# A change to a kernel

A Trainium2 kernel in raw Bass. Each change is traced through the code before it is run; then its result is given, and at the end why.

## The inputs

From the reference program:

~~~python
D_MODEL = 1024
BATCH = 1
SEQ = 512
DEPTH = 1
N_GROUPS = 4
GROUP_WIDTH = D_MODEL // N_GROUPS
HEAD_DIM = 64
GROUP_HEADS = GROUP_WIDTH // HEAD_DIM
CONV_CH = GROUP_WIDTH
CONV_WIDTH = 3
NSA_HEADS = GROUP_HEADS
CMP_LEN = 32
CMP_STRIDE = 16
SLC_LEN = 64
N_SLC = 16
WINDOW = 512
CMP_HIDDEN = GROUP_WIDTH
MLA_HEADS = GROUP_HEADS
Q_LORA = 3 * GROUP_WIDTH // 4
KV_LORA = GROUP_WIDTH // 2
NOPE_DIM = HEAD_DIM
ROPE_DIM = HEAD_DIM // 2
V_DIM = HEAD_DIM
ROPE_THETA = 10000.0
SB_HEADS = GROUP_HEADS
N_BUCKETS = 32
MAX_DISTANCE = 128
D_FF = 4 * D_MODEL
Q_BLOCK = 128
EPS = 1e-6
A_SIZES = [CONV_CH] * 3
NSA_SIZES = [NSA_HEADS * HEAD_DIM] + [HEAD_DIM] * 6 + [3 * NSA_HEADS]
MLA_SIZES = [Q_LORA, KV_LORA, ROPE_DIM]
SB_SIZES = [SB_HEADS * HEAD_DIM] * 3
IN_SIZES = A_SIZES + NSA_SIZES + MLA_SIZES + SB_SIZES
IN_COLS = sum(IN_SIZES)
f32 = jnp.float32
DEPTH_2 = 2
N_MIXERS = 2
CONV_WIDTH_2 = 31
HGRN_HEADS = 8
HGRN_DK = D_MODEL // HGRN_HEADS
CHUNK = 64
def setup_inputs(seed=0):
    out = dict(first_inputs(seed))
    for name, value in second_inputs(seed + 1).items():
        if name != "x":
            out[name + "_2"] = value
    return out
def setup_inputs(seed=0):
    import zlib
    import numpy as np
    out = dict(_drawn_inputs(seed))
    spreads = {}
    factors = {'conv_b': 6.911,
     'nsa_q_norm': 8.0,
     'nsa_k_norm': 8.0,
     'mla_q_a_norm': 7.399,
     'mla_kv_norm': 5.377,
     'mla_q_norm': 8.0,
     'mla_k_norm': 7.435,
     'out_norm_w': 3.776,
     'norm2_w': 3.689,
     'norm1_g_2': 6.578,
     'norm2_g_2': 9.257,
     'ada_b_2': 4.506,
     'conv_dw_b_2': 64.0,
     'conv_ln_g_2': 64.0,
     'conv_ln_b_2': 200.0,
     'hgrn_lb_logits_2': 8.0,
     'hgrn_gn_g_2': 26.929}
    for name, (base, spread) in spreads.items():
        noise = np.random.default_rng([zlib.crc32(name.encode()), seed]).standard_normal(out[name].shape)
        drawn = base * np.exp(spread * noise) if base else spread * noise
        out[name] = __import__('jax').numpy.asarray(drawn.astype(out[name].dtype))
    for name, factor in factors.items():
        out[name] = (out[name] * factor).astype(out[name].dtype)
    return out
~~~

## The kernel

This version passes the check below. Parts that the changes do not touch are left out, as marked.

~~~python
import math
from contextlib import ExitStack
import numpy as np
import concourse.bass as bass
from concourse import mybir
F32 = mybir.dt.float32
F32R = mybir.dt.float32r
I32 = mybir.dt.int32
BF16 = mybir.dt.bfloat16
ALU = mybir.AluOpType
ACT = mybir.ActivationFunctionType
AXX = mybir.AxisListType.X
# ... lines 13 to 20 left out
NRAW = 4
# ... lines 22 to 49 left out
            out += [("up", 4 * (g + 1) + q) for q in range(1, 4)]
    return out
# ... lines 52 to 58 stand in the diff
        for s in FFN_STEPS:
            out.append((name + "1", s[1]) if s[0] == "up" else (name + "2", 4 * s[1] + s[2]))
# ... lines 61 to 69 left out
def interleave(*tasks):
    live = [[list(steps), n, 0] for steps, n in tasks]
    out = []
    while live:
        x = min(live, key=lambda v: (v[2] + 1) / v[1])
        x[2] += 1
        if x[0]:
            out += x[0].pop(0)
        else:
            live.remove(x)
    return out
def wide(v, *dims):
    return bass.AP(v.tensor, v.offset, [list(v.ap[0])] + [list(d) for d in dims])
class Engine:
    def __init__(self, e, own):
        self.e, self.own, self.n, self.met = e, own, 0, {}
        self.table, self.rough = None, False
    def wait_ge(self, sem, value):
        if value > self.met.get(id(sem), 0):
            self.e.wait_ge(sem, value)
            self.met[id(sem)] = value
    def did(self, ins):
        ins.then_inc(self.own, 1)
        self.n += 1
        return self.n
    def settle(self):
        self.wait_ge(self.own, self.n)
# ... lines 97 to 103 left out
    def act(self, out, in_, func, **kw):
        self.load_table(func)
        return self.e.activation(out, in_, func, **kw)
class Names:
    pass
class Banks:
# ... lines 110 to 113 left out
        self.of = {}
        self.mm = 0
    def claim(self, key, b, readers=1, told=True):
        assert key not in self.of
        before = self.emptied[b]
        self.used[b] += told
        self.emptied[b] += readers
        self.of[key] = (b, self.used[b], self.emptied[b])
# ... lines 122 to 125 left out
    def bank(self, key):
        return self.of[key][0]
    def full(self, key):
        b, n, _ = self.of[key]
        return self.full_[b], n
    def evac(self, key):
        b, _, n = self.of[key]
# ... lines 133 to 155 stand in the diff
                turn.append(("co", CO_TURNS[j]))
            turn.append(("av", j))
            if j - 1 in CO_TURNS:
                turn += [("coy", CO_TURNS[j - 1]), ("gsq", 0, CO_TURNS[j - 1])]
        out.append(turn)
    return out
def behind(turns, *more):
    for at, step in more:
        turns[at].append(step)
    return turns
def mix_steps():
# ... lines 167 to 171 left out
    one = chunk(10) + chunk(11) + chunk(12) + chunk(3) + chunk(4) + chunk(5) + chunk(13) + chunk(6) + chunk(7)
    one = behind(one, (0, ("bias",)), *((4 * n + 1, ("tok", c)) for n, c in ((4, 3), (5, 4), (6, 5))),
                 *((4 * n + 2, ("toke", c)) for n, c in ((4, 3), (5, 4), (6, 5))))
    two = behind(chunk(8) + chunk(9) + [[], []], (2, ("tok", 14)), (3, ("toke", 14)), (6, ("t8add",)))
    three = chunk(15) + behind(chunk(16), *((q, ("cmp", 0, q)) for q in range(4)))
    three += behind(chunk(17), (1, ("hid", 0)), (2, ("cmpt", 0)), (3, ("hd", 0)))
# ... lines 178 to 203 stand in the diff
        self.k = k
        self.s, self.p, self.u = k % 2, k % 3, k % 4
        self.kind = "mla" if k < 16 else "sb" if k < 32 else "nsa"
# ... lines 207 to 213 left out
def hgrn_steps():
# ... lines 215 to 218 left out
    def merged(h, more):
        turns, steps, held = project(h, 3) + project(h + 1, 0, 1, 2), [], [("g", h, 2)]
        for step, n in zip([None] + scores(h) + [("ns", h)], (4, 1, 4, 3, 3, 3, 3, 3, 3, 2, 2, 1, 0)):
            steps.append(([step] if step else []) + held)
            held = []
            for _ in range(n):
                steps.append(turns.pop(0))
                _, g, w, q = steps[-1][0]
# ... lines 227 to 231 left out
    more = {4: [[("scs", 4)]] + [[("sc", g), ("scy", g)] for g in range(4)],
            6: [[x] for h in range(3) for x in (("part", h), ("low", h))]}
# ... lines 234 to 248 left out
RS = {n: i + 1 for i, n in enumerate((
    "sc0", "sc4", "y7"))}
# ... lines 251 to 257 stand in the diff
def head_parts(P, h):
    return (P.H.ph[:, h, :], P.H.pl[:, h, :]) if h < 3 else (P.hh[:, h, :], P.hl[:, h, :])
class Program:
    pass
def allocate(nc, ctx, a):
    P = Program()
    P.nc, P.a = nc, a
    def sb(name, shape, dt=F32, where=ctx):
        return where.enter_context(nc.sbuf_tensor(name, shape, dt))
    def sem(name):
        return ctx.enter_context(nc.semaphore(name))
    P.PS = [ctx.enter_context(nc.psum_tensor(f"ps{i}", [128, 512], F32)) for i in range(8)]
    P.own = {n: sem("own_" + n) for n in ("pe", "act", "dve", "sp")}
    Z = P.Z = Names()
    Z.full, Z.evac = [sem(f"full{b}") for b in range(8)], [sem(f"evac{b}") for b in range(8)]
    P.banks = Banks(Z.full, Z.evac)
    Z.x, Z.con, Z.mla, Z.nsin, Z.oh, Z.sc, Z.sc2, Z.mask = (sem(n) for n in (
        "x_in", "con_in", "mla_in", "ns_in", "oh_in", "scr_out", "scr_in", "mask_in"))
    Z.vec, Z.w0, Z.fold = sem("vec_in"), sem("first_low_half"), sem("x_block_folded")
    Z.xb = [sem(f"x_block{c}") for c in range(KC)]
    Z.cond_in = [sem(f"cond_in{i}") for i in range(2)]
    Z.ring = [sem(f"ring{i}") for i in range(NRAW)]
    Z.out = sem("stored")
    Z.whi, Z.wlo, Z.ada, Z.mod, Z.cw1, Z.cond = (sem(n) for n in (
        "w_hi", "w_lo", "ada_col", "mod", "cw1_used", "cond"))
    Z.sq, Z.acc, Z.rs, Z.xn, Z.hh, Z.hl = (sem(n) for n in ("sq", "acc", "rs", "xn", "hh", "hl"))
    Z.sqr, Z.fh, Z.fl = (sem(n) for n in ("hid", "hid_hi", "hid_lo"))
    (Z.kr, Z.sqm, Z.bsum, Z.inv, Z.lat, Z.rot, Z.qr, Z.rq, Z.sb, Z.kk, Z.t8, Z.zeros, Z.bl, Z.pa, Z.pd, Z.lg, Z.hs,
# ... lines 286 to 292 stand in the diff
    Z.two = sem("c_last_two")
    (Z.vw, Z.hw, Z.qsig, Z.f, Z.w, Z.gsig, Z.ds, Z.up, Z.os, Z.ns, Z.y7, Z.lbd, Z.lb, Z.sw) = (sem("h_" + n) for n in (
        "values_half", "hout_used", "qsig", "f", "w", "gsig", "ds", "up", "os", "ns", "y7", "lbd", "lb", "sw"))
    Z.lows = sem("h_low_placed")
    Z.xo, Z.eps, Z.pad, Z.i32 = sem("x_out"), sem("eps"), sem("padding"), sem("i32_in")
    Z.seed, Z.root, Z.pick = sem("seed"), sem("root"), sem("pick")
    P.xT = sb("xT", [128, KC, S])
    P.hh = sb("hh", [128, KC, S], F32R)
    P.hl = sb("hl", [128, KC, S], F32R)
    P.raw = [sb(f"raw{i}", [128, KC, QC]) for i in range(NRAW)]
    P.WH = [sb(f"wh{i}", [128, KC, QC], F32R) for i in range(NSPLIT)]
    P.WL = [sb(f"wl{i}", [128, KC, QC], F32R) for i in range(NSPLIT)]
    P.vec = sb("vec", [128, NVEC])
    P.con = sb("con", [128, 384])
    P.few = sb("few", [128, 8])
    P.epst, P.pick = P.few[:, 0:1], P.few[:, 4:8]
    P.mod = sb("mod", [128, 96])
    P.ag = sb("ag", [128, 32])
    P.R = sb("R", [128, S])
    P.fold = [P.R[:, 128 * i:128 * i + 128] for i in range(3)]
    P.ident, P.ones, P.bd = P.con[:, 0:128], P.con[:, 128:256], P.con[:, 256:384]
    P.sq = [sb(f"nrm_sq{i}", [128, S]) for i in range(2)]
    P.acc = sb("nrm_acc", [128, S])
    M = P.M = Names()
    with ExitStack() as ph:
        M.y = sb("my", [128, 4, 768], where=ph)
        M.vtok = sb("mvt", [128, 4, 384], where=ph)
        M.vml = sb("mvm", [128, 4, 256], where=ph)
        M.L = [sb(f"mL{i}", [128, S], where=ph) for i in range(2)]
        M.P = [sb(f"mP{i}", [128, S], where=ph) for i in range(2)] + [P.acc]
        M.PT = [sb(f"mPT{i}", [128, S], where=ph) for i in range(2)]
        M.st1 = sb("mst", [128, 16], where=ph)
        M.tA, M.tB = P.sq
        M.sqT = [sb(f"msq{i}", [128, S], where=ph) for i in range(2)]
        M.T8 = sb("mT8", [128, 4, S], where=ph)
        M.qn = [sb(f"mqn{i}", [128, S], where=ph) for i in range(2)]
        M.ks = [sb(f"mks{i}", [128, S], where=ph) for i in range(2)]
        M.kw = [sb(f"mkw{i}", [128, S], where=ph) for i in range(2)]
        M.kc2 = [sb(f"mkc{i}", [128, S], where=ph) for i in range(2)]
        M.G = sb("mG", [128, 4, 12], where=ph)
        M.rel = sb("mrel", [32, 4], where=ph)
# ... lines 334 to 342 stand in the diff
        M.rq = sb("mrq", [128, 2, 16], where=ph)
        M.g96 = sb("mg96", [128, 1], where=ph)
        X = P.xT
        M.cs = X[:, 0:2, :].rearrange("p a b -> p (a b)")
        M.cos, M.sin = M.cs[:, 0:S], M.cs[:, S:2 * S]
        M.wq = X[:, 2:4, :]
        M.wkv = X[:, 4, :]
        M.skT = [X[:, 4 + h, :] for h in range(4)]
        M.cq = [X[:, 5, :], X[:, 6, :]]
        M.kv = X[:, 7, :]
        Xf = X[:, 0:3, :].rearrange("p a b -> p (a b)")
        M.C = [Xf[:, 0:S + 1], Xf[:, S + 1:2 * S + 2]]
        M.SQ = [M.tA, M.P[0], M.P[1], M.L[1]]
        M.kraw = M.L[0]
        M.rot = M.PT
        M.stage = M.sqT[0]
        M.junk = M.tB[:, 0:256]
        M.yf = M.y[:, :, :].rearrange("p a b -> p (a b)")
        M.oh = [M.yf[0:32, 512:1024], M.yf[0:32, 1536:1664]]
        M.swp = M.yf[64:96, 2304:2336]
        M.i32 = M.yf[:, 2432:2464]
        M.t8 = M.T8[0:4, 0:2, :].rearrange("p a b -> p (a b)")
        qf = M.qh[:, :, :].rearrange("p a b -> p (a b)")
        kf = M.kh[:, :, :].rearrange("p a b -> p (a b)")
        M.bl = [qf[:, 496 * x:496 * x + 496].rearrange("p (a b) -> p a b", a=16) for x in range(2)]
        M.PcT = qf[:, 992:1504]
        M.Lc, M.Ok, M.Pc = (kf[:, 512 * x:512 * x + 512].rearrange("p (a b) -> p a b", a=16) for x in range(3))
        M.hid = kf[:, 512:768]
        M.va, M.vb = kf[:, 1536:2048], qf[:, 1504:2018]
        M.ya = M.kc2
    P.scr = nc.dram_tensor("scr", [4, 640], F32).ap()
    P.F = {}
# ... lines 375 to 395 left out
        C.two = sb("ctwo", [128, S], where=ph)
        C.sq = [C.sg[0], P.sq[0], P.sq[1], C.sg[1]]
    H = P.H = Names()
    with ExitStack() as ph:
        H.y = sb("hy", [128, 8, S], where=ph)
        H.msk = sb("hmsk", [128, 5, 32], I32, ph)
        H.own = sb("hown", [128, 128], I32, ph)
        H.low = sb("hlow", [128, 4, 32], where=ph)
        H.W = [sb(f"hW{i}", [128, 4, S], where=ph) for i in range(2)]
        H.WB = sb("hWB", [128, 2, S], where=ph)
        H.F = [sb(f"hF{i}", [128, 2, S], where=ph) for i in range(2)]
        H.T = sb("hT", [128, 2, S], where=ph)
        H.qs = [sb(f"hq{i}", [128, S], where=ph) for i in range(2)]
        H.sg = [sb(f"hs{i}", [128, S], where=ph) for i in range(2)]
        H.tmp = sb("htmp", [128, S], where=ph)
        H.kk = sb("hkk", [128, S], where=ph)
        H.AT = sb("hA", [128, 4, S], where=ph)
        H.ph = sb("hph", [128, 3, S], F32R, ph)
        H.pl = sb("hpl", [128, 3, S], F32R, ph)
        H.lb = sb("hlb", [128, 8], where=ph)
        H.omlb = sb("homlb", [128, 8], where=ph)
    P.slabs = slab_list()
    P.index = {s: n for n, s in enumerate(P.slabs)}
    P.split_order = [n for n, s in enumerate(P.slabs) if s[0] in SPLIT_KINDS]
    P.split_pos = {n: p for p, n in enumerate(P.split_order)}
    P.spent = {}
    P.early = {name: P.split_pos[P.index[slab]] + 1 for name, slab in FIRST.items()}
# ... lines 423 to 432 left out
def agcol(P, L, w, c):
    o = 16 * L + 8 * w + c
# ... lines 435 to 441 stand in the diff
def diag(x):
    return wide(x[:, 0:1, 0:128], [S + 128, 4], [1, 128])
K1, Q1, K2, Q2 = range(4)
# ... lines 445 to 454 left out
def totals(x, n, first, d, step, e, B):
    return wide(x[:, d, first:first + 1], [4, n // 4], [step + 512 * (e - d), 2], *([[0, B]] if B > 1 else []))
GROUPS = (5, 5, 5, 5, 5, 5, 5, 8)
# ... lines 458 to 465 stand in the diff
    xh = xh or (lambda k: P.hh[:, k, :])
    xl = xl or (lambda k: P.hl[:, k, :])
    b, before = P.banks.claim_mm(key) if bank is None else P.banks.claim(key, bank)
    wh, wl = P.WH[p % NSPLIT], P.WL[p % NSPLIT]
    c = slice(128 * m, 128 * m + M)
    out = PS[b][0:M, :]
    pe.wait_ge(Z.evac[b], before)
    pe.wait_ge(Z.wlo, p + 1)
    n = len(order)
    for i, k in enumerate(order):
        for w in need(k):
            pe.wait_ge(*w)
        pe.e.matmul(out, wh[:, k, c], xh(k), start=i == 0, stop=False)
        pe.e.matmul(out, wh[:, k, c], xl(k), start=False, stop=False)
        t = pe.e.matmul(out, wl[:, k, c], xh(k), start=False, stop=i == n - 1)
        if i == n - 1:
            t.then_inc(Z.full[b], 1)
            P.spent[p] = P.banks.full(key)
        elif (i + 1) % (n // parts) == 0:
            yield
    yield
def pe_whole(*args, **kw):
    for _ in pe_project(*args, **kw):
        pass
# ... lines 490 to 635 left out
def pe_mix(pe, P):
# ... lines 637 to 640 left out
    def take(key, b, readers=1, told=True):
        _, before = banks.claim(key, b, readers=readers, told=told)
        pe.wait_ge(Z.evac[b], before)
        return PS[b], b
    def take_mm(key):
        b, before = banks.claim_mm(key)
        pe.wait_ge(Z.evac[b], before)
        return PS[b], b
# ... lines 649 to 651 left out
    for step in MIX_STEPS:
# ... lines 653 to 763 left out
        elif kind == "av":
# ... lines 765 to 773 left out
            else:
                pe.wait_ge(*banks.evac(("tok", 3)))
                v, at = M.vtok, 64 * J.w
# ... lines 777 to 797 left out
        elif kind == "cmpt":
            x = step[1]
            o, _ = take(step, 7)
# ... lines 801 to 817 left out
        elif kind == "kcs":
            o, _ = take("kcsum", 7, told=False)
            x = squares("kc")
# ... lines 821 to 839 stand in the diff
            t.then_inc(Z.full[b], 1)
        elif kind == "co":
            i = step[1]
            o, b = take(step, 7)
            pe.wait_ge(*banks.evac("cT"))
# ... lines 845 to 847 left out
        elif kind == "yasum":
            o, b = take_mm("ya")
            pe.wait_ge(Z.yasq, 2)
            for j, x in enumerate((M.va, M.vb)):
                for g in range(4):
# ... lines 853 to 859 stand in the diff
                t = mm(o[:, 128 * g:128 * g + 128], wide(P.pick[:, g:g + 1], [0, 128]), P.fold[2], start=True, stop=True)
            t.then_inc(Z.full[b], 1)
# ... lines 862 to 868 stand in the diff
            t.then_inc(Z.full[b], 1)
# ... lines 870 to 883 stand in the diff
    if not J.soft:
        return P.Z.pd, J.k - 15
    return P.Z.pa, J.k + 1 if J.k < 16 else J.k - 15
def pe_conv(pe, P):
    Z, C, PS, banks = P.Z, P.C, P.PS, P.banks
    mm = pe.e.matmul
    def total(key, b, x, ready, first, last):
        if first:
            _, before = banks.claim(key, b)
# ... lines 893 to 897 left out
    def fold(key, b, x, ready, first, last):
        if first:
            _, before = banks.claim(key, b)
# ... lines 901 to 942 left out
def pe_hgrn(pe, P):
# ... lines 944 to 951 left out
    for step in HGRN_STEPS:
# ... lines 953 to 959 left out
        elif kind == "v":
            x, half = step[1:]
            p = P.split_pos[P.index[("hin", 2 * x + half)]]
            wh, wl = (w[p % NSPLIT][:, :, :].rearrange("p (k two) c -> p k (two c)", two=2) for w in (P.WH, P.WL))
            if half == 0:
                for j, b in enumerate(VALUE_BANKS[x]):
                    _, before = banks.claim(("v", x, j), b)
# ... lines 967 to 1000 left out
        elif kind == "lv":
# ... lines 1002 to 1006 left out
                pe.wait_ge(Z.w, 2 * h + 2)
# ... lines 1008 to 1016 stand in the diff
            h, w = step[1], level_arrays(H, step[1], 7)
# ... lines 1018 to 1037 left out
        elif kind == "pv":
            h = step[1]
            _, before = banks.claim(step, 5)
# ... lines 1041 to 1049 left out
        elif kind == "y7":
            _, before = banks.claim("y7", 6)
            pe.wait_ge(Z.evac[6], before)
            pe.wait_ge(Z.os, 8)
            mm(PS[6][:, :], P.ones, H.tmp[:, :], start=True, stop=True).then_inc(Z.full[6], 1)
        elif kind == "ns":
            h, g = step[1], step[1] % 4
            if g == 0:
# ... lines 1058 to 1071 stand in the diff
            wh, wl = (w[p % NSPLIT][:, h, 128 * (c % 2):128 * (c % 2) + 128] for w in (P.WH, P.WL))
            if h == 0:
# ... lines 1074 to 1077 left out
            pe.wait_ge(Z.hl, HL["hout"] + h + 1)
# ... lines 1079 to 1124 left out
def act_slab(act, P, slab, part=None):
    p = P.split_pos[P.index[slab]] + 1
    if p not in P.early.values():
        act_split(act, P, p, part)
# ... lines 1129 to 1154 left out
def act_rsqrt_of(act, P, key, p, n, cols=slice(0, 512)):
    P.ln_evac = P.banks.evac(key)[1]
    act_rsqrt(act, P, P.banks.bank(key), p, n, cols)
# ... lines 1158 to 1219 left out
def act_mix(act, P):
# ... lines 1221 to 1227 left out
    for step in MIX_STEPS:
# ... lines 1229 to 1347 left out
        elif kind == "qk":
# ... lines 1349 to 1353 left out
            if J.soft:
                scale = -1.0
                if J.kind == "mla":
                    act.wait_ge(Z.sb, J.k + 1)
                    scale = M.rq[:, 1, 4 * J.h + J.i:4 * J.h + J.i + 1]
# ... lines 1359 to 1361 left out
            else:
# ... lines 1363 to 1368 left out
                act.act(M.L[J.s][:, 0:J.n], PS[b][:, 0:J.n], ACT.Sigmoid, scale=-0.125).then_inc(Z.evac[b], 1)
# ... lines 1370 to 1383 left out
        elif kind == "kcq":
# ... lines 1385 to 1392 stand in the diff
                t = act.act(M.vcz[g, h, :], PS[7][g, 0:64], ACT.Copy)
            t.then_inc(Z.evac[7], 1)
        elif kind == "yasq":
            act.wait_ge(*banks.evac(("w", 20)))
            for j, sq in enumerate((M.va, M.vb[:, 0:S])):
                act.act(sq, M.ya[j][:, :], ACT.Square).then_inc(Z.yasq, 1)
        elif kind == "gsq":
# ... lines 1400 to 1407 left out
            act.settle()
            act.did(act.act(M.junk, M.y[:, i, 256 * g:256 * g + 256], ACT.Square, accum_out=M.sc[:, 0, k:k + 1]))
        elif kind == "brs":
# ... lines 1411 to 1429 stand in the diff
            for j, ready in enumerate(((Z.yan, 1), banks.evac("yroot"))):
                act.wait_ge(*ready)
# ... lines 1432 to 1438 stand in the diff
        elif kind == "cTe":
            act_copy(act, P, "cT", M.PcT)
        elif kind == "grs":
# ... lines 1442 to 1446 left out
            act.act(M.sc[:, 2, 0:4], M.sc[:, 1, 0:4], ACT.Exp, scale=-0.5).then_inc(Z.gr, 1)
            act.load_table(ACT.Abs_reciprocal_sqrt)
        elif kind == "gte":
            c = step[1]
            act.wait_ge(*banks.full(("gt", c)))
# ... lines 1452 to 1462 stand in the diff
    def gate(j):
        act_slab(act, P, ("cin", j))
# ... lines 1465 to 1517 left out
def act_hgrn(act, P):
# ... lines 1519 to 1521 left out
    for step in HGRN_STEPS:
# ... lines 1523 to 1546 left out
        elif kind == "v":
            x, half = step[1:]
# ... lines 1549 to 1571 left out
        elif kind == "x256":
            for d in range(2):
# ... lines 1574 to 1576 left out
                act.act(H.AT[:, 2 * d:2 * d + 2, q0:q0 + 256], PS[b][:, :].rearrange("p (x t) -> p x t", x=2),
                        ACT.Copy).then_inc(Z.evac[b], 1)
        elif kind == "pv":
            h = step[1]
            act.wait_ge(*banks.full(step))
            if h:
                act.wait_ge(Z.ns, h)
            act.act(H.tmp[:, :], PS[5][:, :], ACT.Square).then_inc(Z.os, 1)
            if h == 7:
                act.load_table(ACT.Ln)
        elif kind == "y7":
            act.wait_ge(*banks.full("y7"))
            act.wait_ge(*banks.full(("sc", 6)))
            act_rsqrt_of(act, P, "y7", 128, 128)
        elif kind == "scs":
            n = step[1]
# ... lines 1593 to 1599 stand in the diff
            act_split(act, P, P.split_pos[P.index[step[1:]]])
        elif kind == "hout":
            act.wait_ge(*banks.full(("h", 7, 3)))
        elif kind == "part":
# ... lines 1604 to 1606 left out
            else:
                act.wait_ge(*banks.evac(("sc", h)))
            act.act(head_parts(P, h)[0], H.y[:, h, :], ACT.Copy).then_inc(Z.hh, 1)
    act.load_table(ACT.Abs_reciprocal_sqrt)
    act_out_late(act, P)
def act_blocks(act, P, h, l):
# ... lines 1613 to 1616 left out
    for g in range(2):
        at = 64 * (1 - g if l == 6 else g)
# ... lines 1619 to 1664 left out
def dve_slab(dve, P, slab, part=None):
    p = P.split_pos[P.index[slab]] + 1
    if p not in P.early.values():
        dve_split(dve, P, p, part)
def dve_sum_squares(dve, P, name, c):
    Z, n = P.Z, NU[name]
    if 0 < c < 7:
        dve.wait_ge(Z.sq, 8 * n + c + 1)
        dve.wait_ge(Z.acc, 6 * n + c - 7)
        dve.e.tensor_tensor(P.acc[:, :], P.acc[:, :], P.sq[c % 2][:, :], ALU.add).then_inc(Z.acc, 1)
# ... lines 1675 to 1715 left out
def dve_residual(dve, P, key, c, gate):
    b = P.banks.bank(key)
    x = P.xT[:, c, :]
    dve.wait_ge(*P.banks.full(key))
    if gate is None:
        dve.e.tensor_tensor(x, P.PS[b][:, :], x, ALU.add).then_inc(P.Z.evac[b], 1)
    else:
        dve.e.scalar_tensor_tensor(x, P.PS[b][:, :], gate(c), x, ALU.mult, ALU.add).then_inc(P.Z.evac[b], 1)
# ... lines 1724 to 1783 left out
def dve_mix(dve, P):
# ... lines 1785 to 1799 left out
    for step in MIX_STEPS:
# ... lines 1801 to 1958 left out
        elif kind == "kcn":
            seed, two = M.hid[0:64, 0:31], M.hid[0:64, 32:63]
            kc = M.kcT[0:64, 0:31]
            dve.wait_ge(Z.inv, INVERSE["kc"])
# ... lines 1963 to 1968 left out
            dve.wait_ge(*banks.evac("kc"))
            stt(kc, kc, V(P, "kn", 0, p=64), two, ALU.mult, ALU.mult).then_inc(Z.evac[7], 1)
        elif kind == "bre":
            b = banks.bank("yroot")
            dve.wait_ge(*banks.full("yroot"))
            for j, told in enumerate((Z.yan, Z.evac[b])):
# ... lines 1975 to 1980 stand in the diff
                x, k = M.y[:, i, 256 * g:256 * g + 256], 4 * g + i
# ... lines 1982 to 1988 stand in the diff
            dve.wait_ge(*banks.full(("tok", 14)))
            g = M.G[:, :, :]
# ... lines 1991 to 2020 stand in the diff
            dve.did(stt(ss, ss, 0.0, ss, ALU.is_equal, ALU.add))
            dve.settle()
# ... lines 2023 to 2036 left out
        elif kind == "grs":
            dve.wait_ge(Z.gr, 3)
            group_root(0)
            for i in range(4):
                x = M.y[:, i, 0:256]
                ts(x, x, M.sc[:, 2, i:i + 1], None, ALU.mult, ALU.bypass).then_inc(Z.yn, 1)
        elif kind == "gte":
            c, b = step[1], banks.bank(("gt", step[1]))
            dve.wait_ge(Z.hh, HH["wout"] + HH_OUT[c] + 1)
            stt(P.hl[:, c, :], PS[b][:, :], V(P, "on", c), P.hh[:, c, :].bitcast(F32), ALU.mult,
# ... lines 2047 to 2065 stand in the diff
    for i in range(3):
        dve.did(dve.e.memset(C.u[i][:, 0:15], 0.0))
# ... lines 2068 to 2319 left out
def sync_program(e, P):
# ... lines 2321 to 2352 left out
    dma(M.ms[:, :], con("ms", 128)).then_inc(Z.nsin, 16)
# ... lines 2354 to 2361 left out
    dma(M.cs, con("cos", 2 * S)).then_inc(Z.mla, 16)
# ... lines 2363 to 2369 stand in the diff
        if P.slabs[n - NRAW] == ("win", 3):
            sp.wait_ge(*banks.evac(("bias", 0)))
            sp.wait_ge(*banks.evac(("bias", 1)))
            dma(P.scr[:, :], M.t8[:, 0:640]).then_inc(Z.sc, 16)
            sp.wait_ge(Z.sc, 16)
            dma(M.T8[:, :, :], bass.AP(P.scr.tensor, 1, [[1, 128], [640, 4], [1, 512]])).then_inc(Z.sc2, 16)
        for L, name in enumerate(("ffn", "m0")):
            if P.slabs[n - NRAW] == ("ada", 24 * L):
                sp.wait_ge(Z.hl, HL[name] + 1)
                dma(P.F[name].cb[:, :], bass.AP(a["c"].tensor, 0, [[0, 128], [1, 1024]])).then_inc(Z.cond_in[L], 16)
# ... lines 2380 to 2395 left out
def build(nc, a):
    with ExitStack() as ctx:
# ... lines 2398 to 2400 left out
        def _(e):
            tensor_program(e, P)
        @block.scalar
        def _(e):
            scalar_program(e, P)
        @block.vector
        def _(e):
            vector_program(e, P)
        @block.sync
        def _(e):
# ... lines 2411 to 2420 left out
def constants():
# ... lines 2422 to 2428 left out
    inv = (1.0 / (np.float32(10000.0) ** (np.arange(0, 32, 2, dtype=np.float32) / np.float32(32)))).astype(np.float32)
# ... lines 2430 to 2440 left out
def lay(x):
# ... lines 2442 to 2446 left out
    ab, ac, au, nq, kc, vc, ks, vs, kw, vw, ng, cq, ckv, kr, sq, sk, sv = (
        w[:, o[i]:o[i + 1]] for i in range(17))
    zero = np.zeros((1024, 20), np.float32)
    wr = np.concatenate([cq, kr, ng, zero, ckv, ks, kw, nq, vs, vw, sv, kc, vc, sq, sk,
                         au[:, :128], ac[:, :128], ab[:, :128], au[:, 128:], ac[:, 128:], ab[:, 128:]], 1)
# ... lines 2452 to 2459 stand in the diff
    f["m02"] = _cols(g["mlp_w2_2"][0], 4)
# ... lines 2461 to 2465 left out
    hi = g["hgrn_w_in_2"][0].reshape(1024, 5, 8, 128).transpose(0, 2, 1, 3).reshape(1024, 5120)
    hi = hi.reshape(1024, 8, 5, 128)
# ... lines 2468 to 2534 left out
~~~

## The check

Each version is built for the chip and then run in the instruction-level simulator with its race detector on. The run must end, and the outputs must be finite and agree with the reference within bounds. A version can fail by a data race, a semaphore race, a deadlock, NaN or inf, wrong values, a read of memory that it has not written, or a refusal by the build. The simulator fills memory that was never written with NaN and refuses most reads of bytes that still belong to an earlier tile.

## Change 1, to the kernel above

~~~diff
--- before.py
+++ after.py
@@ -52,7 +52,7 @@
 FFN_STEPS = ffn_steps()
 def slab_list():
     L = [("win", i) for i in range(9)] + [("cw1", 0), ("cw1", 1), ("win", 9), ("cw1", 2), ("cw1", 3)]
-    L += [("wout", i) for i in range(4)] + [("woutb", 0)]
+    L += [("wout", 0), ("wout", 1), ("woutb", 0), ("woutb", 1)]
     def ffn(name, extra):
         ex = list(extra)
         out = []
@@ -133,23 +133,23 @@
         return self.evac_[b], n
 CHUNKS = (0, 1, 2, 10, 11, 12, 3, 4, 5, 13, 6, 7, 8, 9, 15, 16, 17, 18, 19, 20)
 PLACE = {c: i for i, c in enumerate(CHUNKS)}
-OUT_ORDER = (0, 1, 4, 5, 6, 7, 2, 3)
+OUT_EARLY, OUT_LATE = (4, 5, 6, 7), (0, 1, 2, 3)
 UNITS = {u: i for i, u in enumerate((
     "cq0", "cq1", "kv", "n0", "n1", "n2", "k0", "k1", "k2", "k3", "q0", "q1", "q2", "q3", "kc"))}
 INVERSE = {u: i + 1 for i, u in enumerate(("cq", "kv", "n0", "n1", "n2", "k0", "k1", "k2", "k3", "rq", "kc", "ya"))}
 def chunk(c, parts=4):
     return [[("w", c, q, parts)] for q in range(parts)]
-CO_TURNS = {40: 3, 46: 2, 54: 1, 62: 0}
+CO_TURNS = {56: 3, 58: 2, 60: 1, 62: 0}
 def jobs(lo, hi):
     out = []
     for k in range(lo, hi + 3):
         turn = []
         if lo <= k - 2 < hi:
             turn.append(("pt", k - 2))
+        if lo <= k - 1 < hi and 16 <= k - 1 < 32:
+            turn.append(("scan", k - 1))
         if k < hi:
             turn.append(("qk", k))
-        if lo <= k - 1 < hi and 16 <= k - 1 < 32:
-            turn.append(("scan", k - 1))
         if lo <= k - 3:
             j = k - 3
             if j in CO_TURNS:
@@ -178,26 +178,22 @@
     three += behind(chunk(18), *((q, ("cmp", 1, q)) for q in range(4)))
     three += behind(chunk(19), (1, ("hid", 1)), (2, ("cmpt", 1)), (3, ("hd", 1)))
     three += behind(chunk(20), (0, ("kc",)), (1, ("kcq",)), (2, ("kcs",))) + [[("yasq",)], [("yasum",)]]
-    three = behind(three, *((2 * i + 10, ("gsq", 1, i)) for i in range(4)))
-    J = behind(jobs(0, 64), *((22 + 4 * i, ("gsq", 2, i)) for i in range(4)))
+    J = behind(jobs(0, 64), *((22 + 4 * i, ("gsq", 2, i)) for i in range(4)), *((20 + 2 * i, ("gsq", 1, i)) for i in range(4)))
     J[32].insert(0, ("brs", 0))
-    J = behind(J, (33, ("yrt",)), (33, ("kcn",)), (33, ("kct",)), (34, ("yrs",)), (34, ("ysc", 1)), (35, ("bre",)), (35, ("csoft",)), (35, ("gt", 4)),
-               (36, ("yhl",)), (36, ("brs", 1)), (36, ("gte", 4)), (36, ("gt", 5)), (37, ("gte", 5)), (37, ("ysc", 2)), (37, ("cl",)),
-               (38, ("cexp",)), (38, ("gt", 6)), (39, ("cw",)), (39, ("gte", 6)), (39, ("gt", 7)), (40, ("cT",)), (40, ("gte", 7)),
-               (41, ("cTe",)))
+    J[46][0:0] = [("yb",), ("yrt",), ("kcn",), ("kct",)]
+    J = behind(J, (33, ("ysc", 1)), (36, ("brs", 1)), (37, ("ysc", 2)), *((46 + c // 6, x) for c in (4, 5, 6, 7) for x in (("gt", c), ("gte", c))),
+               (48, ("yrs",)), (49, ("bre",)), (50, ("yhl",)), (51, ("csoft",)), (51, ("cl", 0)), (52, ("cl", 1)), (53, ("cexp",)),
+               (53, ("cw", 0)), (54, ("cw", 1)), (54, ("cT",)), (55, ("cTe",)))
     out = [x for turns in zip(chunk(0, 8), chunk(1, 8)) for t in turns for x in t]
     out += [x for t in chunk(2) for x in t]
     out += interleave((prep, 23), (one, 36))
     out += J[0] + J[1] + two[0] + two[1] + interleave((J[2:16], 14), (two[2:], 8))
     out += [("zeros",), ("bl", 0), ("bl", 1)]
-    out += interleave((J[16:32], 16), (three, 26))
-    out += [x for t in J[32:38] for x in t]
-    passes = [[("wo", c, q)] for c in range(8) for q in range(6)]
-    passes = behind(passes, *((6 * c + 6, ("wor", c)) for c in range(7)))
-    early, late = passes[:-12], passes[-12:]
-    out += interleave((J[38:], 29), (early, len(early)))
-    out += [("grs",)] + [x for t in late[:8] for x in t] + [("gt", 2), ("gt", 3), ("gte", 2), ("gte", 3)]
-    return out + [x for t in late[8:] for x in t]
+    out += interleave((J[16:46], 30), (three, 26))
+    passes = behind([[("wo", c, q)] for c in range(8) for q in range(4)], *((4 * c + 4, ("wor", c)) for c in range(7)))
+    out += J[46] + J[47] + interleave((J[48:], 19), (passes, 32))
+    late = [("wob", c) for c in range(6)]
+    return out + [("grs",)] + late + [("gt", 2), ("gt", 3), ("gte", 2), ("gte", 3)]
 MIX_STEPS = mix_steps()
 class Job:
     def __init__(self, k):
@@ -251,7 +247,7 @@
 NU = {"mix": 0, "ffn": 1, "conv": 2, "m0": 3, "hgrn": 4, "m1": 5, "final": 6}
 HH = {n: 8 * i for i, n in enumerate(("mix", "wout", "ffn", "conv", "cout", "m0", "hgrn", "hout", "m1"))}
 HL = {"mix": 0, "wout": 8, "ffn": 10, "conv": 18, "cout": 26, "m0": 34, "hgrn": 42, "hout": 50, "m1": 58}
-HH_OUT = {c: n for n, c in enumerate(OUT_ORDER)}
+HH_OUT = {c: n for n, c in enumerate([c for s in MIX_STEPS if s[0] in ("gte", "bre") for c in (s[1:] or (0, 1))])}
 FIRST = {"ffn": ("ffn1", 0), "conv": ("cin", 0), "m0": ("m01", 0), "hgrn": ("hin", 0), "m1": ("m11", 0)}
 def level_arrays(H, h, l):
     return H.WB if l % 2 else H.W[h % 2]
@@ -286,7 +282,7 @@
      Z.kc, Z.cl, Z.ce, Z.cp, Z.yasq, Z.yan, Z.gr, Z.yn, Z.gate) = (sem("m_" + n) for n in (
         "kr", "sqm", "bsum", "inv", "lat", "rot", "qr", "rq", "sb", "kk", "t8", "zeros", "bl", "pa", "pd", "lg", "hs",
         "kc", "cl", "ce", "cp", "yasq", "yan", "gr", "yn", "gate"))
-    Z.gx, Z.yrt = sem("m_gx"), sem("m_yrt")
+    Z.gx, Z.yrt, Z.kz = sem("m_gx"), sem("m_yrt"), sem("m_kz")
     (Z.dg, Z.ysum, Z.yc, Z.var_sq, Z.vs, Z.yd, Z.vseed, Z.vroot, Z.yr, Z.ys, Z.taps) = (sem("c_" + n) for n in (
         "dg", "ysum", "yc", "var_sq", "var_sum", "yd", "var_seed", "var_root", "yr", "ys", "taps_in"))
     Z.u4 = [sem(f"c_shifts_in{i}") for i in range(3)]
@@ -334,9 +330,9 @@
         M.cw2 = sb("mcw2", [128, 2, 2, 64], where=ph)
         M.vcz = sb("mvcz", [128, 4, 64], where=ph)
         M.hd = sb("mhd", [128, 2, 2, 32], where=ph)
-        M.kcT = sb("mkcT", [128, 32], where=ph)
         M.sc = sb("msc", [128, 4, 16], where=ph)
         M.ms = sb("mms", [128, 128], where=ph)
+        M.kcT = M.ms[:, 0:64]
         M.mc = sb("mmc", [128, S], where=ph)
         M.qh = sb("mqh", [128, 4, S], where=ph)
         M.kh = sb("mkh", [128, 4, S], where=ph)
@@ -435,7 +431,7 @@
     return P.ag[:, o:o + 1]
 def pieces(P, p, part=None):
     kind, i = P.slabs[P.split_order[p]]
-    n = 6 if kind == "wout" else 3 if kind == "houtb" else 8
+    n = 3 if kind == "houtb" else 8
     return slice(0, n) if part is None else slice(n // 2 * part, n // 2 * part + n // 2)
 def arrival(P, n):
     return P.Z.ring[n % NRAW], 16 * (n // NRAW + 1)
@@ -458,8 +454,6 @@
 def shift_copy(P, j, g, s):
     i, n = j % 3, S + 4 * GROUPS[j] - 4
     return P.C.u4[i][32 * s:32 * s + 32, g, 0:n], P.C.u[i][32 * g:32 * g + 32, s:s + n]
-def across(x, g, n):
-    return wide(x[32 * g:32 * g + 32, 32 * g:32 * g + 1], [0, n])
 def pe_project(pe, P, key, slab, m, need, xh=None, xl=None, M=128, order=range(KC), bank=None, parts=1):
     Z, PS = P.Z, P.PS
     p = P.split_pos[P.index[slab]]
@@ -821,19 +815,18 @@
             mm(o[0:64, 0:31], ones[0:64, 0:64], x[0:64, 0:31], start=True, stop=True).then_inc(Z.bsum, 1)
         elif kind == "csoft":
             pe.wait_ge(*banks.evac("n2"))
+            o, b = take("cl", 7)
+            pe.wait_ge(Z.kc, 1)
             for par in range(2):
-                hp = slice(64 * par, 64 * par + 64)
-                o, b = take_mm(("cl", par))
-                pe.wait_ge(Z.kc, 1)
                 for i in range(4):
                     cnt = 8 * i + 7
                     for hh in range(2):
-                        c0 = (2 * i + hh) * 32
-                        t = mm(o[:, c0:c0 + cnt], M.qn[hh][hp, i * 128:(i + 1) * 128], M.kcT[hp, 0:cnt], start=True,
+                        c0 = 256 * par + (2 * i + hh) * 32
+                        t = mm(o[:, c0:c0 + cnt], M.qn[hh][:, i * 128:(i + 1) * 128], M.kcT[:, 32 * par:32 * par + cnt], start=True,
                                stop=True)
-                t.then_inc(Z.full[b], 1)
+            t.then_inc(Z.full[b], 1)
         elif kind == "cT":
-            o, b = take_mm("cT")
+            o, b = take("cT", 7)
             pe.wait_ge(Z.cp, 1)
             for i in range(4):
                 t = tr(o[:, i * 128:(i + 1) * 128], M.Pc[:, 4 * i:4 * i + 4, :].rearrange("p a b -> p (a b)"), ident)
@@ -853,7 +846,7 @@
                     t = mm(o[32 * g:32 * g + 32, 0:128], ones[:, 0:32], x[:, 128 * g:128 * g + 128], start=j == 0, stop=j == 1)
             t.then_inc(Z.full[b], 1)
         elif kind == "yrs":
-            o, b = take_mm("yroot")
+            o, b = take("yroot", 7)
             pe.wait_ge(Z.pick, 1)
             pe.wait_ge(Z.yrt, 1)
             for g in range(4):
@@ -862,7 +855,7 @@
         elif kind == "gt":
             c = step[1]
             g = c // 2 - 1
-            o, b = take(step, 7 if g else c)
+            o, b = take_mm(step) if g else take(step, 4 + c)
             pe.wait_ge(Z.yn, {1: 4, 2: 8, 0: 12}[g])
             for i in range(4):
                 t = tr(o[:, i * 128:(i + 1) * 128], M.y[:, i, 128 * (c - 2):128 * (c - 1)], ident)
@@ -870,14 +863,23 @@
         elif kind == "wo":
             c, q = step[1:]
             if q == 0:
-                live["out", c] = pe_project(pe, P, ("wo", c), ("wout", c // 2), c % 2, lambda k: out_ready(P, OUT_ORDER[k]),
-                                            lambda k: P.hh[:, OUT_ORDER[k], :], lambda k: P.hl[:, OUT_ORDER[k], :],
-                                            order=range(6), parts=6)
+                live["out", c] = pe_out_columns(pe, P, ("wo", c), "wout", OUT_EARLY, 4)
             next(live["out", c])
-    for c in range(8):
-        pe_whole(pe, P, ("wout", c), ("woutb", 0), c % 2, lambda t: out_ready(P, 2 + t % 2),
-                 lambda t: P.hh[:, 2 + t % 2, :], lambda t: P.hl[:, 2 + t % 2, :], order=(c // 2 * 2, c // 2 * 2 + 1),
-                 bank=(4, 5, 2, 3, 6, 7, 4, 5)[c])
+        elif kind == "wob":
+            c = step[1]
+            live["late", c] = pe_out_columns(pe, P, ("wout", c), "woutb", OUT_LATE, 2, c)
+            next(live["late", c])
+    for c in range(6):
+        next(live["late", c])
+    for c in (6, 7):
+        for _ in pe_out_columns(pe, P, ("wout", c), "woutb", OUT_LATE, 1, c):
+            pass
+def pe_out_columns(pe, P, key, kind, blocks, parts, bank=None):
+    c = key[1]
+    at = 4 * (c // 2 % 2)
+    return pe_project(pe, P, key, (kind, c // 4), c % 2, lambda k: out_ready(P, blocks[k - at]),
+                      lambda k: P.hh[:, blocks[k - at], :], lambda k: P.hl[:, blocks[k - at], :], order=range(at, at + 4),
+                      bank=bank, parts=parts)
 def out_ready(P, k):
     return [(P.Z.hl, HL["wout"] + k + 1)] if k < 2 else [P.banks.evac(("gt", k))]
 def weights_made(P, J):
@@ -1008,9 +1010,10 @@
             pe.wait_ge(Z.up, 8 * h + l)
             n = 32 if l < 5 else 64
             for j in range(4):
-                for g in range(128 // n):
-                    k, q = 128 * j + n * g, 128 * j + n * (1 - g if l == 6 else g)
-                    t = mm(PS[b][n * g:n * g + n, n * j:n * j + n], w[:, K1, k:k + n], w[:, Q1, q:q + n], start=True,
+                for g in range(4):
+                    k, half = 128 * j + 32 * g, 32 * g // n * n
+                    q = 128 * j + (64 - half if l == 6 else half)
+                    t = mm(PS[b][32 * g:32 * g + 32, n * j:n * j + n], w[:, K1, k:k + 32], w[:, Q1, q:q + n], start=True,
                            stop=True)
             t.then_inc(Z.full[b], 1)
         elif kind == "x128":
@@ -1058,14 +1061,19 @@
                 _, before = banks.claim(("ns", h // 4), 7, told=False)
                 pe.wait_ge(Z.evac[7], before)
             pe.wait_ge(Z.os, h + 1)
-            mm(PS[7][32 * g:32 * g + 32, :], P.ones[:, 0:32], H.tmp[:, :], start=True, stop=True).then_inc(Z.ns, 1)
+            for q in range(4):
+                t = mm(PS[7][32 * q:32 * q + 32, 128 * g:128 * g + 128], P.ones[:, 0:32], H.tmp[:, 128 * q:128 * q + 128],
+                       start=True, stop=True)
+            t.then_inc(Z.ns, 1)
         elif kind == "sc":
             h, g = step[1], step[1] % 4
             _, before = banks.claim(step, 6)
             pe.wait_ge(Z.evac[6], before)
             pe.wait_ge(Z.rs, RS["sc0" if h < 4 else "sc4"])
-            mm(PS[6][:, :], across(P.ident, g, 128), P.R[32 * g:32 * g + 32, :], start=True,
-               stop=True).then_inc(Z.full[6], 1)
+            for q in range(4):
+                t = mm(PS[6][:, 128 * q:128 * q + 128], wide(P.ident[:, 32 * q:32 * q + 1], [0, 128]),
+                       P.R[:, 128 * g:128 * g + 128], start=True, stop=True)
+            t.then_inc(Z.full[6], 1)
         elif kind == "ho":
             c, h = step[1:]
             p = P.split_pos[P.index[("hout", c // 2)]]
@@ -1385,8 +1393,9 @@
             b = banks.bank("kc")
             act.wait_ge(*banks.full("kc"))
             square("kc", PS[b][0:64, 0:31], 64, 31)
+            act.wait_ge(Z.zeros, 1)
+            act.wait_ge(Z.kz, 1)
             act.act(M.kcT[0:64, 0:31], PS[b][0:64, 0:31], ACT.Copy).then_inc(Z.evac[b], 1)
-            act.wait_ge(Z.zeros, 1)
             act.wait_ge(*banks.full("vc"))
             for h in range(4):
                 g = slice(32 * h, 32 * h + 31)
@@ -1411,19 +1420,21 @@
             g = slice(4 + 4 * step[1], 8 + 4 * step[1])
             act.rough = True
             act.settle()
-            if step[1] == 0:
-                act.wait_ge(Z.bsum, UNITS["kc"] + 1)
-                act.wait_ge(*banks.full("ya"))
-                b = banks.bank("ya")
-                kc, ya = M.hid[0:64, 0:31], P.fold[0]
-                act.did(act.act(kc, PS[7][0:64, 0:31], ACT.Ln, scale=1.0 / 64, bias=P.epst[0:64, :]))
-                act.did(act.act(ya, PS[b][:, 0:128], ACT.Ln, scale=1.0 / 256, bias=P.epst[:, :]))
             act.did(act.act(M.sc[:, 1, g], M.sc[:, 0, g], ACT.Ln, scale=1.0 / 256, bias=P.epst[:, :]))
             act.settle()
-            if step[1] == 0:
-                act.act(kc, kc, ACT.Exp, scale=-0.5).then_inc(Z.inv, 1)
-                act.act(ya, ya, ACT.Exp, scale=-0.5).then_inc(Z.inv, 1)
             act.act(M.sc[:, 2, g], M.sc[:, 1, g], ACT.Exp, scale=-0.5).then_inc(Z.gr, 1)
+            act.rough = False
+        elif kind == "yb":
+            act.rough = True
+            act.wait_ge(Z.bsum, UNITS["kc"] + 1)
+            act.wait_ge(*banks.full("ya"))
+            b = banks.bank("ya")
+            kc, ya = M.hid[0:64, 0:31], P.fold[0]
+            act.did(act.act(kc, PS[7][0:64, 0:31], ACT.Ln, scale=1.0 / 64, bias=P.epst[0:64, :]))
+            act.did(act.act(ya, PS[b][:, 0:128], ACT.Ln, scale=1.0 / 256, bias=P.epst[:, :]))
+            act.settle()
+            act.act(kc, kc, ACT.Exp, scale=-0.5).then_inc(Z.inv, 1)
+            act.act(ya, ya, ACT.Exp, scale=-0.5).then_inc(Z.inv, 1)
             act.rough = False
         elif kind == "bre":
             act.wait_ge(*banks.full(("w", 20)))
@@ -1432,7 +1443,7 @@
                 act.act(P.hh[:, j, :], M.ya[j][:, :], ACT.Copy).then_inc(Z.hh, 1)
         elif kind == "kct":
             act.wait_ge(*banks.evac("kcsum"))
-            act.act(M.kcT[64:128, 0:31], M.kcT[0:64, 0:31], ACT.Copy).then_inc(Z.kc, 1)
+            act.act(M.kcT[64:128, 32:63], M.kcT[0:64, 0:31], ACT.Copy).then_inc(Z.kc, 1)
         elif kind == "cexp":
             act.wait_ge(Z.cl, 1)
             act.act(M.Pc, M.Lc, ACT.Exp, scale=0.125).then_inc(Z.ce, 1)
@@ -1452,11 +1463,13 @@
             act.act(P.hh[:, c, :], PS[banks.bank(("gt", c))][:, :], ACT.Copy, scale=V(P, "on", c)).then_inc(Z.hh, 1)
         elif kind == "wo":
             c, q = step[1:]
-            if c % 2 == 0 and q in (1, 2):
-                act_slab(act, P, ("wout", c // 2), q - 1)
-    for part in range(2):
-        act_slab(act, P, ("woutb", 0), part)
+            if c % 4 == 0 and q in (1, 2):
+                act_slab(act, P, ("wout", c // 4), q - 1)
+        elif kind == "wob" and step[1] < 2:
+            act_slab(act, P, ("woutb", 0), step[1])
     for c in range(KC):
+        if c in (4, 5):
+            act_slab(act, P, ("woutb", 1), c - 4)
         act_square_x(act, P, "ffn", c, P.banks.evac(("wout", c)))
 def act_conv(act, P):
     Z, C, PS, banks = P.Z, P.C, P.PS, P.banks
@@ -1593,7 +1606,7 @@
             act.wait_ge(Z.ns, 4 if n == 4 else 7)
             if n == 3:
                 act.wait_ge(*banks.full(("sc", 3)))
-            act_rsqrt_of(act, P, ("ns", 0 if n == 4 else 1), 32 * n, 128)
+            act_rsqrt_of(act, P, ("ns", 0 if n == 4 else 1), 128, 128, slice(0, 128 * n))
             if n == 3:
                 act.load_table(ACT.Sigmoid)
         elif kind == "split":
@@ -1975,6 +1988,8 @@
                 stt(M.ya[j][:, :], M.ya[j][:, :], V(P, "on", j), PS[b][:, :], ALU.mult, ALU.mult).then_inc(told, 1)
         elif kind == "ysc":
             g = step[1]
+            if g == 1:
+                dve.e.memset(M.kcT, 0.0).then_inc(Z.kz, 1)
             dve.wait_ge(Z.gr, g)
             group_root(g)
             for i in range(4):
@@ -1982,7 +1997,7 @@
                 ts(x, x, M.sc[:, 2, k:k + 1], None, ALU.mult, ALU.bypass).then_inc(Z.yn, 1)
         elif kind == "yhl":
             for j in range(2):
-                dve.wait_ge(Z.hh, HH["wout"] + j + 1)
+                dve.wait_ge(Z.hh, HH["wout"] + HH_OUT[j] + 1)
                 tt(P.hl[:, j, :], M.ya[j][:, :], P.hh[:, j, :].bitcast(F32), ALU.subtract).then_inc(Z.hl, 1)
         elif kind == "toke" and step[1] == 14:
             b = banks.bank(("tok", 14))
@@ -1991,30 +2006,31 @@
             ts(g, PS[b][:, 0:48].rearrange("p (j d) -> p j d", j=4), 1.0, None, ALU.add, ALU.bypass).then_inc(Z.evac[b], 1)
             dve.wait_ge(*banks.evac(("tok", 14)))
             dve.e.reciprocal(g, g).then_inc(Z.gate, 1)
-        elif kind == "cl":
+        elif step == ("cl", 0):
             dve.wait_ge(Z.t8, 1)
             dve.wait_ge(Z.zeros, 1)
+            b = banks.bank("cl")
+            dve.wait_ge(*banks.full("cl"))
             for par in range(2):
-                b = banks.bank(("cl", par))
-                dve.wait_ge(*banks.full(("cl", par)))
                 for i in range(4):
                     cnt, x0 = 8 * i + 7, 96 + 128 * i
-                    z = PS[b][:, 64 * i:64 * i + 64].rearrange("p (a b) -> p a b", a=2)[:, :, 0:cnt]
+                    z = PS[b][:, 256 * par + 64 * i:256 * par + 64 * i + 64].rearrange("p (a b) -> p a b", a=2)[:, :, 0:cnt]
                     t = tt(wide(M.Lc[:, 4 * i + par, 0:1], [64, 2], [1, cnt]), z,
                            wide(M.T8[:, par, x0:x0 + 1], [2 * S, 2], [-16, cnt]), ALU.add)
-                t.then_inc(Z.evac[b], 1)
+            t.then_inc(Z.evac[b], 1)
+        elif step == ("cl", 1):
             mx = M.sc[:, 1, :]
-            dve.wait_ge(*banks.evac(("cl", 0)))
-            dve.wait_ge(*banks.evac(("cl", 1)))
+            dve.wait_ge(*banks.evac("cl"))
             dve.wait_ge(*banks.full(("cmpt", 1)))
             dve.did(dve.e.tensor_reduce(mx, M.Lc, AXX, ALU.max, negate=False))
             dve.did(ts(M.Ok, M.Lc, -1e29, None, ALU.is_gt, ALU.bypass))
             dve.settle()
             tt(M.Lc, M.Lc, wide(mx, [1, 16], [0, 32]), ALU.subtract).then_inc(Z.cl, 1)
-        elif kind == "cw":
-            ss, rs, wg = (M.sc[:, k, :] for k in (1, 2, 3))
+        elif step == ("cw", 0):
             dve.wait_ge(Z.ce, 1)
             tt(M.Pc, M.Pc, M.Ok, ALU.mult).then_inc(Z.cp, 1)
+        elif step == ("cw", 1):
+            ss, rs, wg = (M.sc[:, k, :] for k in (1, 2, 3))
             dve.wait_ge(Z.cp, 1)
             dve.did(dve.e.tensor_reduce(ss, M.Pc, AXX, ALU.add))
             dve.settle()
@@ -2047,19 +2063,21 @@
                 ALU.subtract).then_inc(Z.evac[b], 1)
         elif kind == "wo":
             c, q = step[1:]
-            if c % 2 == 0 and q in (2, 3):
-                dve_slab(dve, P, ("wout", c // 2), q - 2)
+            if c % 4 == 0 and q in (2, 3):
+                dve_slab(dve, P, ("wout", c // 4), q - 2)
+        elif kind == "wob" and step[1] < 2:
+            if step[1] == 0:
+                dve_residual(dve, P, ("wo", 7), 7, None)
+            dve_slab(dve, P, ("woutb", 0), step[1])
         elif kind == "wor":
             dve.wait_ge(Z.x, 128)
             dve_residual(dve, P, ("wo", step[1]), step[1], None)
-    dve_residual(dve, P, ("wo", 7), 7, None)
     for c in range(KC):
         dve.wait_ge(*banks.evac(("wo", c)))
         dve_residual(dve, P, ("wout", c), c, None)
-        if c < 2:
-            dve_slab(dve, P, ("woutb", 0), c)
-        else:
-            dve_sum_squares(dve, P, "ffn", c - 1)
+        dve_sum_squares(dve, P, "ffn", c - 1)
+        if c in (4, 5):
+            dve_slab(dve, P, ("woutb", 1), c - 4)
 def dve_conv(dve, P):
     Z, C, PS, banks = P.Z, P.C, P.PS, P.banks
     tt, ts, stt = dve.e.tensor_tensor, dve.e.tensor_scalar, dve.e.scalar_tensor_tensor
@@ -2363,7 +2381,7 @@
     dma(M.wq, a["wq"]).then_inc(Z.mla, 16)
     dma(M.wkv, a["wkv"]).then_inc(Z.mla, 16)
     for n in range(NRAW, len(P.slabs)):
-        if P.slabs[n - NRAW] == ("wout", 0):
+        if P.slabs[n - NRAW] == ("cw1", 2):
             sp.wait_ge(Z.pd, 16)
             for c in range(KC):
                 dma(P.xT[:, c, :], a["xT"][c]).then_inc(Z.x, 16)
@@ -2452,8 +2470,8 @@
     f["win"] = _cols(wr, 10)
     f["cw1"] = _cols(g["cmp_w1"][0].reshape(4096, 256), 1)
     wo = _cols(g["w_out"][0], 4)
-    f["wout"] = np.ascontiguousarray(wo[:, :, OUT_ORDER])
-    f["woutb"] = np.ascontiguousarray(wo[:, :, 2:4].transpose(1, 0, 2, 3).reshape(1, 128, 8, 256))
+    for name, blocks in (("wout", OUT_EARLY), ("woutb", OUT_LATE)):
+        f[name] = np.ascontiguousarray(wo[:, :, blocks].reshape(2, 2, 128, 4, 256).transpose(0, 2, 1, 3, 4).reshape(2, 128, 8, 256))
     f["ffn1"] = _cols(g["ffn_w1"][0], 16)
     f["ffn2"] = _cols(g["ffn_w2"][0], 4)
     f["m01"] = _cols(g["mlp_w1_2"][0], 16)
~~~

### Trace

1. Hunks in order.
- Slabs: `wout` ×2 and `woutb` ×2 replace 4+1.
- `OUT_EARLY`/`OUT_LATE`, `CO_TURNS`, and scan before qk.
- `mix_steps` is rescheduled: `three` runs over J[16:46], and `yb`, `wob`, `cl 0/1`, `cw 0/1` are new.
- `HH_OUT` is derived from the steps; semaphore `kz` is added.
- `M.kcT` moves into `M.ms[:, 0:64]`.
- `pieces` loses its `wout` case; `across` goes.
- `csoft`, `cT` and `yrs` use bank 7; `gt` uses mm banks or 6/7.
- `wo`/`wob` go through `pe_out_columns`.
- hgrn `lv`, `ns`, `sc` matmuls are split by quadrant.
- ACT and DVE get matching edits; the xT load moves to `("cw1", 2)`; weights are repacked.

2. Weights. `wo[:, :, blocks]` is (4,128,4,256). After reshape and transpose it is (2,128,2,4,256), so output c sits in slab c//4, at k = 4*(c//2%2)+block, column half c%2. `at = 4 * (c // 2 % 2)`, `range(at, at + 4)` and `blocks[k - at]` give the same. For c=0, 3, 7: slab 0 at 0; slab 0 at 4; slab 1 at 4. Consistent.

3. Generators. With n=4 and parts=4, yields follow i=0,1,2 and the end: four `next` calls for q=0..3. With parts=2 the first `next` covers blocks 0,1 and the second covers 2,3. `out_ready` for 2,3 asks `banks.evac(("gt", k))` only in the second half, after both `gt` claims, so no key is missing.

4. Could `wob` 4 deadlock, since it waits `Z.wlo` for `("woutb", 1)` before the second halves run, while `act_slab(act, P, ("woutb", 1), c - 4)` stands in the last loop behind `evac(("wout", c - 1))`? At first sight this is a cycle. But `act_slab` computes `p = P.split_pos[P.index[slab]] + 1`: it splits the next slab. Thus `("woutb", 0)` at `wob` 0 and 1 makes `woutb` 1, and the call in the last loop makes `ffn1` 0. `("wout", 1)` at c=4 makes `woutb` 0, and `("wout", 0)` at c=0 makes `wout` 1. DVE uses the same rule and steps. The cycle is gone.

5. Banks at the end. `wob` takes banks 0..5, `gt` 2,3 take 6,7, and `wout` 6,7 take 6,7 after those evacuate. Output `wo` 7 may still hold an mm bank when `wob` claims it. DVE drains it at `wob` 0, after only `grs` and earlier steps, none of which needs a later PE step. `wor` 0..6 are at pass indices 4..28, inside 32.

6. Final loop. DVE at c=4 does residual 4, squares 3, slab part 0; ACT does its slab part before square 4, which needs evac of `wout` 4. `dve_sum_squares` gets c=-1 and 0, which the printed guard `if 0 < c < 7` skips. Sums 1..6 all occur. No cycle appears.

7. `HH_OUT`. The steps give gte 4,5 (turn 46), gte 6,7 (47), bre (49), gte 2,3. The comprehension yields 4,5,6,7,0,1,2,3, ACT's increment order. `yhl` waits `HH_OUT[j] + 1`, so 5 and 6 past the base. `Z.hl` counts for blocks 0,1 stay 9 and 10.

8. hh overwrite: does gte 4 overwrite hh while `win` chunks still read it? `three` finishes before J[46], and `full(("gt", 4))` follows chunk 20 on PE. The Trainium skill's TensorE page says matmuls complete in program order, so the wait covers those reads.

9. Bank 7 order: kcsum, yroot (48), cl (51), cT (54), then co at j=56, turn 59, onward. `kcn` increments evac[7], `bre` drains yroot, `("cl", 0)` drains cl, ACT drains cT; each claim waits for the previous evac. `cTe` at 55 precedes co. `gsq 0` falls at j=57,59,61,63, the last after av 63.

10. kcT. Who writes all 64 columns before PE reads them? `dve.e.memset(M.kcT, 0.0).then_inc(Z.kz, 1)` at turn 33. ACT waits `Z.kz` in `kcq`, about turn 41, then writes rows 0:64, cols 0:31. `kcn` scales them, and `kct` writes rows 64:128, cols 32:63. The other halves stay zero, so a 128-row contraction for par 0 or 1 isolates one head. PE waits `Z.kc`, which follows them all. Columns reach 256+7*32+31 = 511, one bank.

11. Does the memset destroy a mask still needed? The lines that read `M.ms` are left out. The memset is placed after scan 31 (turn 32) on DVE, and the printed `cl` takes its additive bias from `T8`, not from `M.ms`. No printed nsa line uses `M.ms`. This remains a residual risk without a printed failure.

12. Is the split of `brs` ordered? `yb` sits at J[46]; kcs and yasum are earlier in `three`. `Z.inv` still gets kc then ya. `Z.gr` reaches 1, 2, 3 by brs 0, brs 1, grs. `gsq 1` at 20..26 follows mla's last av (turn 18). `mx` at turn 52 overwrites `sc[:, 1]` only after `ysc 2` waited gr 2.

13. Hidden `M.Ok`/`M.hid` overlap: both start at kf 512. Closed.

14. xT load. The index of `("cw1", 2)` is 12, so n=16; slabs up to 15 are issued before `Z.pd` 16. Job 31 needs no slab beyond those, so no deadlock. `three` now overlaps this load: do chunks 15..20 touch xT? The printed conv buffers are `va`, `vb` (kf, qf) and `kc2`, outside X; the chunk evacuation lines are left out. Job 31's pd covers `skT` and `C`.

15. Scan before qk: scan k-1 needs qk k-1, one turn earlier, so the order stays topological.

16. hgrn `lv`: for n=64, g=0..3 gives half 0,0,64,64 and q = 64-half at l=6, the former 64*(1-g). For n=32, q=32g. `ns` puts head g, token 128q+t at row 32q, column 128g+t. `sc` selects row 32q by `ident[:, 32q]` over all 128 R rows. `act_rsqrt_of(..., 128, 128, slice(0, 128 * n))` requests all those rows: 512 columns, then 384 for heads 4..6. Every quadrant is written by a 32-row output, so no unwritten row enters the contraction. Starts 0/32/64/96 are legal, and nothing accumulates across the repeated start flags.

17. Forecast. The `wob` 4 cycle closes on the `+ 1` in `act_slab`. The riskiest new access is the memset of `M.ms[:, 0:64]`, whose consumers are ordered by `act.wait_ge(Z.kz, 1)`; its earlier readers are unseen, as are some buffers shared between the later `three` and nsa jobs. No printed line yields a fault, so a pass is the likelier result.

Verdict before the run: it passes the check (chance of passing: 75 in 100).

### Result

The version passed the check.

## Why change 1 passed

A near version failed with a data race:

~~~text
PsumBankConflict: PSUM bank conflict (core 0): PE WRITE(ps7) and the earlier PE WRITE(ps7) both use PSUM bank 7, partitions 0-31, and nothing orders them: the earlier instruction is PE instruction #1015 and engine PE is only synchronized with PE instructions through #999. PSUM collision: two Tensor Engine matmuls from different row tiles (stationary operands at SBUF partitions 0 and 64, tiling mode 64x128) write the same PSUM bank quadrant (partitions 0-127 and 0-127) without ordering. The PE array runs different row tiles of one tiling mode concurrently; on trn2 this is NRT error 1004 (PSUM_COLLISION) at 4 or more fp32 columns per matmul and silently wrong sums at 1-2 columns.
[cut]
~~~

From that version to this one:

~~~diff
--- before.py
+++ after.py
@@ -283,5 +283,5 @@
         "kr", "sqm", "bsum", "inv", "lat", "rot", "qr", "rq", "sb", "kk", "t8", "zeros", "bl", "pa", "pd", "lg", "hs",
         "kc", "cl", "ce", "cp", "yasq", "yan", "gr", "yn", "gate"))
-    Z.gx, Z.yrt = sem("m_gx"), sem("m_yrt")
+    Z.gx, Z.yrt, Z.kz = sem("m_gx"), sem("m_yrt"), sem("m_kz")
     (Z.dg, Z.ysum, Z.yc, Z.var_sq, Z.vs, Z.yd, Z.vseed, Z.vroot, Z.yr, Z.ys, Z.taps) = (sem("c_" + n) for n in (
         "dg", "ysum", "yc", "var_sq", "var_sum", "yd", "var_seed", "var_root", "yr", "ys", "taps_in"))
@@ -331,7 +331,7 @@
         M.vcz = sb("mvcz", [128, 4, 64], where=ph)
         M.hd = sb("mhd", [128, 2, 2, 32], where=ph)
-        M.kcT = sb("mkcT", [128, 32], where=ph)
         M.sc = sb("msc", [128, 4, 16], where=ph)
         M.ms = sb("mms", [128, 128], where=ph)
+        M.kcT = M.ms[:, 0:64]
         M.mc = sb("mmc", [128, S], where=ph)
         M.qh = sb("mqh", [128, 4, S], where=ph)
@@ -819,10 +819,9 @@
             pe.wait_ge(Z.kc, 1)
             for par in range(2):
-                hp = slice(64 * par, 64 * par + 64)
                 for i in range(4):
                     cnt = 8 * i + 7
                     for hh in range(2):
                         c0 = 256 * par + (2 * i + hh) * 32
-                        t = mm(o[:, c0:c0 + cnt], M.qn[hh][hp, i * 128:(i + 1) * 128], M.kcT[hp, 0:cnt], start=True,
+                        t = mm(o[:, c0:c0 + cnt], M.qn[hh][:, i * 128:(i + 1) * 128], M.kcT[:, 32 * par:32 * par + cnt], start=True,
                                stop=True)
             t.then_inc(Z.full[b], 1)
@@ -1395,6 +1394,7 @@
             act.wait_ge(*banks.full("kc"))
             square("kc", PS[b][0:64, 0:31], 64, 31)
+            act.wait_ge(Z.zeros, 1)
+            act.wait_ge(Z.kz, 1)
             act.act(M.kcT[0:64, 0:31], PS[b][0:64, 0:31], ACT.Copy).then_inc(Z.evac[b], 1)
-            act.wait_ge(Z.zeros, 1)
             act.wait_ge(*banks.full("vc"))
             for h in range(4):
@@ -1444,5 +1444,5 @@
         elif kind == "kct":
             act.wait_ge(*banks.evac("kcsum"))
-            act.act(M.kcT[64:128, 0:31], M.kcT[0:64, 0:31], ACT.Copy).then_inc(Z.kc, 1)
+            act.act(M.kcT[64:128, 32:63], M.kcT[0:64, 0:31], ACT.Copy).then_inc(Z.kc, 1)
         elif kind == "cexp":
             act.wait_ge(Z.cl, 1)
@@ -1989,4 +1989,6 @@
         elif kind == "ysc":
             g = step[1]
+            if g == 1:
+                dve.e.memset(M.kcT, 0.0).then_inc(Z.kz, 1)
             dve.wait_ge(Z.gr, g)
             group_root(g)
~~~

The place where it could most easily have broken is `csoft`. In the kernel before the change, `hp = slice(64 * par, 64 * par + 64)` gave stationary operands starting at partitions 0 and 64, and `take_mm(("cl", par))` made a separate claim for each half. The change makes one claim, `take("cl", 7)`, so both halves write bank 7.

The near version kept the `hp` slices. Its message reports bank 7, stationary operands at partitions 0 and 64, and tiling mode 64x128. The message names instruction numbers rather than lines, but `csoft` holds the only PE lines that differ between the two versions, and its outputs span partitions 0-127 as the message says, so the pair is a `par` 0 and a `par` 1 matmul of `csoft`.

The rule is in the message and in the Trainium skill's PSUM page: different row tiles of one tiling mode may not write one bank quadrant at the same time, and software must order them. Disjoint columns do not help.

In this version `M.qn[hh][:, i * 128:(i + 1) * 128]` contracts all 128 partitions, so there is one row tile. The sums stay right because `dve.e.memset(M.kcT, 0.0)` zeroes the halves that `M.kcT[64:128, 32:63]` and `M.kcT[0:64, 0:31]` leave, and `act.wait_ge(Z.kz, 1)` orders the copies after the memset. The chip was not run.

The trace in hindsight. The forecast was right. Step 10 decided it: it followed the memset, the two copies and the "128-row contraction". It read the shape as a question of values, and no step asked whether stationary operands at partitions 0 and 64 could share bank 7. Step 17 therefore ranked the memset as the riskiest access and missed the row tiles.

Step 11 rested on left-out readers of `M.ms` and on an unseen scan body; step 14 rested on left-out evacuation lines. The pass settles both for the simulator only.

To carry over. When matmuls that had separate PSUM banks are merged into one bank, check the start partition of each stationary slice.
